# A change to a kernel

A Trainium2 kernel in raw Bass. Each change is traced through the code before it is run; then its result is given, and at the end why.

## The inputs

From the reference program:

~~~python
D_MODEL = 1024
BATCH = 1
SEQ = 512
DEPTH = 2
N_MIXERS = 2
HEAD_DIM = 128
N_MAIN_HEADS = 12
N_MEM_HEADS = 4
N_MEM = 256
INNER = (N_MAIN_HEADS + N_MEM_HEADS) * HEAD_DIM
MAIN_W = N_MAIN_HEADS * HEAD_DIM
MEM_W = N_MEM_HEADS * HEAD_DIM
RET_KEY_DIM = HEAD_DIM // 2
BLOCK_Q = 128
RET_CHUNK = 128
ROPE_BASE = 10000.0
EPS = 1e-6
NEG = -1e30
FOX_IN = 3 * MAIN_W + N_MAIN_HEADS + MEM_W + INNER
RET_IN = 2 * N_MAIN_HEADS * RET_KEY_DIM + MAIN_W + MEM_W + INNER
N_FOX = len(range(0, DEPTH, N_MIXERS))
N_RET = len(range(1, DEPTH, N_MIXERS))
DEPTH_2 = 1
GRID_W = 64
CTX_LEN = 256
D_HYENA = 512
D_GLA = D_MODEL - D_HYENA
GLA_HEADS = 4
GLA_DK = D_GLA // 2
GLA_DV = D_GLA
GLA_HEAD_DK = GLA_DK // GLA_HEADS
GLA_HEAD_DV = GLA_DV // GLA_HEADS
GATE_RANK = 16
GATE_NORMALIZER = 16.0
GLA_CHUNK = 64
SHORT_CONV = 3
FILTER_EMB = 33
FILTER_BANDS = (FILTER_EMB - 1) // 2
FILTER_HIDDEN = 64
FAST_DECAY_PCT = 0.3
SLOW_DECAY_PCT = 1.5
DECAY_TARGET = 1e-2
D_FF = 4 * D_MODEL
def setup_inputs(seed=0):
    out = dict(first_inputs(seed))
    for name, value in second_inputs(seed + 1).items():
        if name != "x":
            out[name + "_2"] = value
    return out
def setup_inputs(seed=0):
    import zlib
    import numpy as np
    out = dict(_drawn_inputs(seed))
    spreads = {}
    factors = {'mem_norm_g': 8.0,
     'ctx_2': 3.322,
     'c_ctx_2': 4.573,
     'conv_b_2': 4.389,
     'gk_w_fwd_2': 3.048,
     'gk_b_fwd_2': 8.0,
     'gk_w_bwd_2': 4.036,
     'gk_b_bwd_2': 8.0,
     'gla_norm_2': 8.0,
     'norm_mlp_2': 3.795}
    for name, (base, spread) in spreads.items():
        noise = np.random.default_rng([zlib.crc32(name.encode()), seed]).standard_normal(out[name].shape)
        drawn = base * np.exp(spread * noise) if base else spread * noise
        out[name] = __import__('jax').numpy.asarray(drawn.astype(out[name].dtype))
    for name, factor in factors.items():
        out[name] = (out[name] * factor).astype(out[name].dtype)
    return out
~~~

## The kernel

This version passes the check below. Parts that the changes do not touch are left out, as marked.

~~~python
import math
from contextlib import ExitStack
import numpy as np
import concourse.bass as bass
from concourse import mybir
ALU = mybir.AluOpType
ACT = mybir.ActivationFunctionType
AX = mybir.AxisListType
F32 = mybir.dt.float32
F32R = mybir.dt.float32r
BF16 = mybir.dt.bfloat16
U32 = mybir.dt.uint32
KB = 1024
BASE = 16640
NRAW, NW = 5, 3
T = 512
# ... lines 17 to 97 left out
PLAN = weight_plan()
S_TILES = [u for u, w in enumerate(w for w in PLAN if w[0] != "ada") if w[0] == "s"]
# ... lines 100 to 106 left out
        self.at, self.complete = {}, False
# ... lines 108 to 117 left out
    def also(self, *name):
        self.marks.at[name] = self, self.n
# ... lines 120 to 124 left out
    def wait_ge(self, *marks):
        for m in marks:
            if m and self.seen.get(m[0], 0) < m[1]:
                self.seen[m[0]] = m[1]
                self.eng.wait_ge(m[0].sem, m[1])
class Tally:
    def wait_ge(self, *a):
        pass
    def then_inc(self, *a):
        pass
# ... lines 135 to 138 left out
def nothing(*a):
    pass
class Feed:
    def __init__(self, split=nothing, ada=nothing, fold=nothing, load=nothing):
# ... lines 143 to 145 left out
    def split_next(self):
        if self.i >= len(PLAN):
# ... lines 148 to 150 left out
        kind, g, k, _ = PLAN[i]
# ... lines 152 to 169 left out
    def take(self):
        u = self.taken
        self.taken += 1
        while self.made <= u + 2 and self.split_next():
            pass
        self.fold_until(u)
        return u
    def unit(self, beside=None):
        self.take()
        if beside:
            beside()
        self.take()
def low_by_dve(l, tile):
    n = 16 * l + (tile - 11 if tile >= 12 else 5 + tile)
    return n % 3 == 0 or (l, tile) == (1, 11)
def program(nc, a, out):
    with ExitStack() as stack:
        build(nc, a, out, stack)
def build(nc, a, out, stack):
    done = Marks()
    signals = []
    def signal(name, by=1):
        s = Signal(done, stack.enter_context(nc.semaphore(name)), by)
        signals.append(s)
        return s
    def at(name, shape, kb, dt=F32, extra=0):
        return nc.alloc_sbuf_tensor_at(name, shape, dt, offset=BASE + int(kb * KB) + extra)
    by_pe, by_dve, by_act, by_pool = (signal(n) for n in ("tensor_done", "vector_done", "scalar_done", "gpsimd_done"))
    raw_in = [signal("raw_in%d" % i, 16) for i in range(NRAW)]
    x_in, par_in = [signal("x_in%d" % i, 16) for i in range(4)], signal("par_in", 16)
    mem_in = [signal("mem_in%d" % i, 16) for i in range(2)]
    swap_in = [signal("swap_in%d" % i, 16) for i in range(2)]
# ... lines 202 to 208 stand in the diff
    raw = at("raw", [128, NRAW, 1024], 0)
    wh = at("wh", [128, NW, 1024], 20, F32R)
    wl = at("wl", [128, NW, 1024], 32, F32R)
    X = at("X", [128, 8, T], 44)
    HH = at("HH", [128, 8, T], 60, F32R)
    HL = at("HL", [128, 8, T], 76, F32R)
    OH = at("OH", [128, 16, T], 92, F32R)
    OL = at("OL", [128, 16, T], 124, F32R)
    km = [at("km0", [128, 4, 256], 108), at("km1", [128, 4, 256], 156)]
    vm = [at("vm0", [128, 2, T], 112), at("vm1", [128, 2, T], 160)]
    ident = at("ident", [128, 128], 164)
    onesr = at("ones", [128, 128], 164.5, F32R)
    ones = onesr[:, :].bitcast(F32)
    mask = at("mask", [128, 128], 165)
    par = at("par", [128, NPAR], 165.5)
    o1 = 165.5 * KB + 4 * ((NPAR + 7) // 8 * 8)
    small = {}
    for n, w in (("eps", 8), ("sc", 8), ("scc", 8), ("mod", 48), ("modc", 16), ("gx", 8), ("gxc", 8), ("gx2", 8), ("gfx", 8),
                 ("mx", 8), ("nmx", 8), ("sum", 8), ("rs", 8), ("cq", 48), ("tq", 16)):
        small[n] = at(n, [128, w], 0, F32, int(o1))
        o1 += 4 * w
    assert o1 <= 167.5 * KB, o1
    eps, mod, modc = small["eps"], small["mod"], small["modc"]
    one = eps[:, 1:2]
    nmx, sm, rs = small["nmx"], small["sum"], small["rs"]
    gx, gxc, gx2, gfx = small["gx"], small["gxc"], small["gx2"], small["gfx"]
    rcol, chs, SH, col = small["tq"], small["tq"][:, 0:4], small["rs"], small["tq"]
    cq = small["cq"][:, :].rearrange("p (i h) -> p i h", i=4)
    ada_acc = [at("ada%d" % i, [128, 1024], o) for i, o in enumerate((140, 144, 201.5, 104))]
    C0 = 167.5
    T1, T2 = at("T1", [128, T], C0 + 30), at("T2", [128, T], C0 + 32)
    R = at("R", [128, T], C0 + 38)
    ACC = at("ACC", [128, T], C0 + 24)
    ACC2 = at("ACC2", [128, T], C0 + 22)
    MX = at("MX", [128, 8, 256], 148)
    MH, ML = at("MH", [128, 8, 256], 124, F32R), at("ML", [128, 8, 256], 132, F32R)
    maskf = at("maskf", [128, 128], 183.5)
    onesf = at("onesf", [128, 128], 184)
    RM = at("RM", [128, 1, 256], C0 + 8)
    Z0 = at("Z0", [128, T], 92, BF16)
    Kt, Qt = at("Kt", [128, 2, T], C0), at("Qt", [128, 2, T], C0 + 4)
    Vt, Zt = at("Vt", [128, 4, 256], C0 + 8), at("Zt", [128, 2, T], C0 + 12)
    Sc, PT = at("Sc", [128, 1280], C0 + 16), at("PT", [128, 1280], C0 + 21)
# ... lines 252 to 257 stand in the diff
    PL, VL = at("PL", [128, 1152], 52, F32R), at("VL", [128, 3, 256], 57, F32R)
    sums = nc.dram_tensor("sums_dram", (12, T), F32, kind="Internal").ap()
    RS = at("RS", [128, T], C0 + 2)
    QR, KR = at("QR", [128, T], C0), at("KR", [128, T], C0 + 4)
    PT2 = [PT, at("PTodd", [128, 1280], 156)]
    RQH, RKH = at("RQH", [128, T], 44, F32R), at("RKH", [128, T], 46, F32R)
    RQL, RKL = at("RQL", [128, T], C0, F32R), at("RKL", [128, T], C0 + 4, F32R)
    RVL = at("RVL", [128, 3, 256], 161, F32R)
    RPH = [at("RPH%d" % i, [128, 1152], 48 + 4.5 * i, F32R) for i in range(2)]
    RPL = [at("RPL0", [128, 1152], C0 + 21, F32R), at("RPL1", [128, 1152], 156, F32R)]
    kept_x = nc.dram_tensor("x_dram", (128, 8, T), F32, kind="Internal").ap()
    QX, KX = at("QX", [128, T], C0 + 6), at("KX", [128, T], C0 + 16)
    QS, KS_ = at("QS", [128, T], C0 + 18), at("KSw", [128, T], C0 + 26)
    DT = [at("D%d" % i, [128, T], C0 + 34 + 2 * i) for i in range(2)]
    SQ = at("SQ", [128, T], C0 + 28)
    COS, SIN = at("COS", [128, T], 144), at("SIN", [128, T], 146)
    UR, US = at("UR", [128, 4, T], C0), at("US", [128, 4, T], C0 + 8)
    FW = at("FW", [128, 3, 128], C0 + 18)
    FO, FH, EN = at("FO", [128, 1024], 156), at("FH", [128, T], 160), at("EN", [128, T], 162)
    FA, FZ, DEL = at("FA", [128, T], C0 + 26), at("FZ", [128, T], C0 + 34), at("DEL", [128, T], C0 + 36)
    A1 = at("A1", [128, T], C0 + 16)
    FTH, FTL = at("FTH", [128, 4, 2, 256], 124, F32R), at("FTL", [128, 4, 2, 256], 132, F32R)
    FTR, IT = at("FTR", [128, 4, 2, 256], 60), at("IT", [128, 2, 2, T], 132)
    URH, USH = at("URH", [128, 4, T], 68, F32R), at("USH", [128, 4, T], 84, F32R)
    URL, USL = at("URL", [128, 4, T], C0, F32R), at("USL", [128, 4, T], C0 + 8, F32R)
    KS = at("KS", [128, 8, T], 140)
    CX = at("CX", [128, 8, 256], 92)
    UT = at("UT", [128, 4, T], 156)
    UKH, UKL = at("UKH", [128, 4, T], C0 + 16, F32R), at("UKL", [128, 4, T], 108, F32R)
    X1 = at("X1", [128, 2, T], C0 + 26)
    R2 = at("R2", [128, T], C0 + 20)
    X0 = at("X0", [128, 4, T], 100)
    Y = at("Y", [128, 8, T], C0)
# ... lines 291 to 296 left out
    OG, LG = at("OG", [128, 4, T], C0), at("LG", [128, 2, 4, 256], C0 + 8)
    KC, VC = at("KC", [128, 2, 256], C0 + 16), at("VC", [128, 2, T], C0 + 18)
    LC, GC = at("LC", [128, 2, 2, 256], C0 + 22), at("GC", [128, 256], C0 + 26)
    MS = at("MS", [128, 6, 128], C0 + 34)
    T3 = at("T3", [128, T], C0 + 28)
# ... lines 302 to 308 left out
    KEC = [at("KEC%d" % d, [128, 2, 128], C0 + 28 + d) for d in range(2)]
# ... lines 310 to 312 left out
    FIRST_UP = [i for i, w in enumerate(PLAN) if w[1] == "up"][0]
    E = [at("E%d" % j, [128, T], C0 + 34 + 2 * j) for j in range(2)]
    WS = at("WS", [128, 2, 1024], 156)
    SH_, SL_ = at("SH", [128, NS, 1024], C0, F32R), at("SL", [128, NS, 1024], C0 + 12, F32R)
    XW, XS = at("XW", [128, 8, T], 140), [at("XS%d" % n, [128, 2, 2, 256], C0 + 26 + 8 * n) for n in range(2)]
    XSH, XSL = at("XSH", [128, 2, 4, 2, 256], 124, F32R), at("XSL", [128, 2, 4, 2, 256], 140, F32R)
    PS = at("PS", [128, 4, 256], C0 + 26)
# ... lines 320 to 330 left out
    def gate_columns(u):
        return wh[:, u % NW, :].rearrange("p (k n) -> p k n", k=8)
    def gate_rows(i):
        return raw[:, i % NRAW, :].rearrange("p (k n) -> p k n", k=8)[:, :, 0:32]
# ... lines 335 to 353 left out
    def tensor(pe):
        free = {i: () for i in range(8)}
        def mm(dst, w, x, start, stop):
            return pe.eng.matmul(dst, w, x, start=start, stop=stop, skip_group_check=True)
# ... lines 358 to 366 left out
        feed = Feed(fold=fold)
        def halves_of(u, n):
            q = u % NW
            return (wh[:, q, :].rearrange("p (k n) -> p k n", k=n), wl[:, q, :].rearrange("p (k n) -> p k n", k=n))
        def features(tag, xh, xl, kts, first, last, banks, u, hi=nothing, lo=nothing, by_k=False, hooks=None, kh=0, keep=False):
            w = halves_of(u, 4)
            if by_k:
                for k in range(4):
                    kk = kts[k]
                    for nt in range(2):
                        b, c = banks[nt], slice(128 * nt, 128 * nt + 128)
                        s0 = first and k == 0
                        pe.wait_ge(done("high", u), hi(kk), *(free[b] if s0 else ()))
                        mm(bank[b], w[0][:, k, c], xh[:, kk, :], s0, False)
                        pe.wait_ge(done("low", u))
                        mm(bank[b], w[1][:, k, c], xh[:, kk, :], False, False)
                    for nt in range(2):
                        b, c = banks[nt], slice(128 * nt, 128 * nt + 128)
                        pe.wait_ge(lo(kk))
                        i = mm(bank[b], w[0][:, k, c], xl[:, kk, :], False, last and k == 3)
# ... lines 387 to 389 left out
            for nt in range(0 if by_k else 2):
                b, c = banks[nt], slice(128 * nt, 128 * nt + 128)
                for k in range(4):
                    kk = kts[k]
                    s0 = first and k == 0
                    pe.wait_ge(done("high", u), hi(kk), *(free[b] if s0 else ()))
                    mm(bank[b], w[0][:, k, c], xh[:, kk, :], s0, False)
                    pe.wait_ge(lo(kk))
                    mm(bank[b], w[0][:, k, c], xl[:, kk, :], False, False)
# ... lines 399 to 401 left out
                for k in range(4):
                    i = mm(bank[b], w[1][:, k, c], xh[:, kts[k], :], False, last and k == 3)
# ... lines 404 to 414 left out
        def tokens(tag, xh, xl, n, kh, banks, u, lo=nothing, keep=False):
            w = halves_of(u, 4)
            for t in range(n):
                b = banks[t // 2]
                o = bank[b][:, 256 * (t % 2):256 * (t % 2) + 256]
                for k in range(4):
                    kk = 4 * kh + k
                    s0 = kh == 0 and k == 0
                    ha, la = xh[:, kk, 128 * t:128 * t + 128], xl[:, kk, 128 * t:128 * t + 128]
                    pe.wait_ge(done("high", u), done("low", u), lo(kk), *(free[b] if s0 else ()))
                    mm(o, ha, w[0][:, k, :], s0 and t % 2 == 0, False)
                    mm(o, la, w[0][:, k, :], False, False)
                    i = mm(o, ha, w[1][:, k, :], False, kh == 1 and k == 3)
                i.then_inc(*by_pe("unit", tag, t // 2))
            if not keep:
                by_pe.also("w free", u)
            if kh:
                for j in range(len(banks)):
                    free[banks[j]] = (done("kept", tag, j),)
        def unit_f(tag, banks=(0, 1), hi=nothing, lo=nothing, by_k=0, beside=None, hooks=None):
            for kh in range(2):
                features(tag, HH, HL, range(4 * kh, 4 * kh + 4), kh == 0, kh == 1, banks, feed.take(), hi, lo,
                         by_k > kh, hooks, kh)
                if kh == 0 and beside:
                    beside()
        def unit_t(tag, beside=None):
            for kh in range(2):
# ... lines 442 to 464 stand in the diff
            free[b] = (done("kept", tag, 0),)
        def scales(tag, acc, n):
            pe.wait_ge(done("squared", tag), done("ones"), *free[6])
            mm(bank[6][:, 0:n], ones[:, :], acc[:, 0:n], True, True).then_inc(*by_pe("sum", tag))
            free[6] = (done("sum kept", tag),)
            pe.wait_ge(*free[7])
            for t in range(n // 128):
                i = mm(bank[7][:, t:t + 1], acc[:, 128 * t:128 * t + 128], ones[:, 0:1], t == 0, t == n // 128 - 1)
            i.then_inc(*by_pe("sum col", tag))
            free[7] = (done("sum col kept", tag),)
        def mem_keys(l, j, b, beside=None):
            for kh in range(2):
                u = feed.take()
                w = halves_of(u, 4)
                for nt in range(2):
                    o, c = bank[b][:, 256 * nt:256 * nt + 256], slice(128 * nt, 128 * nt + 128)
                    for k in range(4):
                        kk = 4 * kh + k
                        s0 = kh == 0 and k == 0
                        pe.wait_ge(done("high", u), done("h", "mem", kk), *(free[b] if s0 else ()))
                        mm(o, w[0][:, k, c], MH[:, kk, :], s0 and nt == 0, False)
                        pe.wait_ge(done("l", "mem", kk))
                        mm(o, w[0][:, k, c], ML[:, kk, :], False, False)
                    pe.wait_ge(done("low", u))
                    for k in range(4):
                        i = mm(o, w[1][:, k, c], MH[:, 4 * kh + k, :], False, kh == 1 and k == 3)
# ... lines 491 to 498 left out
        def mem_scores(l, h):
            pe.wait_ge(done("q", ("qm", 2 * l + h // 2), h % 2), done("kept", ("km", l, h // 2), 0))
            for i in range(4):
                b = 2 + i // 2
                pe.wait_ge(*free[b])
                mm(bank[b][:, 256 * (i % 2):256 * (i % 2) + 256], Qt[:, h % 2, 128 * i:128 * i + 128], km[l][:, h, :],
                   i % 2 == 0, i % 2 == 1).then_inc(*by_pe("m scored", l, h, i))
            for i in range(2):
                free[2 + i] = (done("m exp", l, h, 2 * i + 1),)
        def mem_turn(l, h):
            pe.wait_ge(done("m probs", l, h))
            for j in range(2):
                b = (4, 7)[j]
                pe.wait_ge(*free[b])
                for i in range(4):
                    e = turn(bank[b][:, 128 * i:128 * i + 128], S4[:, i, 128 * j:128 * j + 128])
                e.then_inc(*by_pe("m turned", l, h, j))
                free[b] = (done("m pt", l, h, j),)
        def mem_attend(l, h):
            pe.wait_ge(done("kept", ("vm", l, h // 2), 0), *free[5])
            for j in range(2):
                pe.wait_ge(done("m pt", l, h, j))
                e = mm(bank[5], vm[l][:, j, 128 * h:128 * h + 128], PT[:, T * j:T * j + T], j == 0, j == 1)
            e.then_inc(*by_pe("m out", l, h))
            free[5] = (done("z used", l, 12 + h),)
        pe.wait_ge(done("zeros"))
        for n in range(18):
# ... lines 526 to 532 stand in the diff
        mem_keys(0, 1, 3)
        scales("mem", ACC2, 256)
        unit_f(("zm", 0))
        mem_scores(0, 0)
        mem_values(0, 0, 5)
        mem_values(0, 1, 6)
        mem_turn(0, 0)
        mem_scores(0, 1)
        mem_keys(1, 0, 6)
        mem_attend(0, 0)
        unit_f(("qm", 1))
        mem_turn(0, 1)
        mem_scores(0, 2)
        mem_keys(1, 1, 6)
        mem_attend(0, 1)
        mem_values(1, 0, 7)
        unit_f(("zm", 1))
        mem_turn(0, 2)
        mem_scores(0, 3)
        mem_values(1, 1, 6)
        mem_attend(0, 2)
        pe.wait_ge(done("gates summed"), *free[6])
        for i in range(4):
            e = turn(bank[6][:, 128 * i:128 * i + 128], CT[:, 128 * i:128 * i + 128])
        e.then_inc(*by_pe("gates turned"))
        free[6] = (done("cq"),)
        def fox_scores(h):
# ... lines 560 to 619 left out
        def project_out(l, steps, last_sum=nothing):
            for n in range(4):
                for q, k in enumerate(out_order(l, n)):
                    u = feed.take()
                    pe.wait_ge(*(done("l", "o", l, kk) for kk in range(k, k + 4)))
                    features(("out", l, n), OH, OL, range(k, k + 4), q == 0, q == 3, (0, 1), u, kh=q,
                             hooks=[nothing, nothing, last_sum, nothing] if (l, n, q) == (1, 0, 1) else None)
# ... lines 627 to 720 left out
        def phases(tag, x_cos, x_sin, ft, banks, which=range(4)):
            for n in which:
                (xh, xl), cs, k0 = ((x_cos, 0, 0), (x_cos, 0, 2), (x_sin, 1, 0), (x_sin, 1, 2))[n]
                b, c = banks[n], slice(128 * ft, 128 * ft + 128)
                pe.wait_ge(done("dft high", 1), *free[b])
                for k in (k0, k0 + 1):
                    mm(bank[b], FTH[:, k, cs, c], xh[:, k, :], k == k0, False)
                    mm(bank[b], FTH[:, k, cs, c], xl[:, k, :], False, False)
                pe.wait_ge(done("dft low"))
                for k in (k0, k0 + 1):
                    i = mm(bank[b], FTL[:, k, cs, c], xh[:, k, :], False, k == k0 + 1)
# ... lines 732 to 737 left out
        free[6] = (done("sum kept", "x2"),)
        pe.wait_ge(done("squared", "x2 gf"), *free[7])
        mm(bank[7], ones[:, :], ACC2[:, :], True, True).then_inc(*by_pe("sum", "x2 gf"))
        free[7] = (done("sum kept", "x2 gf"),)
# ... lines 742 to 751 left out
        free[4] = (done("even sum kept"),)
# ... lines 753 to 774 left out
        free[4] = (done("sum kept", "ctx"),)
# ... lines 776 to 796 left out
        slot_gates("latent", u, HH, HL, T, 4)
        slot_gates("latent ctx", u, CH, CL, 256, 5, *hi_lo("ctx"))
# ... lines 799 to 808 left out
        def both_k(kh):
            u = feed.take()
            features(("gk", 0), HH, HL, range(4 * kh, 4 * kh + 4), kh == 0, kh == 1, (0, 1), u, kh=kh, keep=True)
            tokens(("kc", 0), CH, CL, 2, kh, (4,), u, lambda k: done("l", "ctx", k))
        def both_v(half, kh):
            u = feed.take()
            tokens(("gv", half), HH, HL, 4, kh, (0, 1), u, keep=True)
# ... lines 816 to 944 left out
        out2(1, 0, [nothing, lambda: gla_sum(1, (2, 3)), nothing, nothing])
        out2(2, 0)
        for n, kh in OUT2[3:]:
            out2(n, kh, [nothing, first_shift, nothing, nothing] if (n, kh) == (3, 1) else None)
# ... lines 949 to 956 left out
        unit_f(("up", 0), (0, 1), *hi_lo("x3"), hooks=[nothing, first_tiles, first_scale, nothing])
        def seven(u):
            for kh in range(2):
# ... lines 960 to 966 left out
                def of_x(j, h):
                    return [x[:, 4 * kh + 2 * j:4 * kh + 2 * j + 2, 256 * h:256 * h + 256] for x in (HH, HL)]
# ... lines 969 to 1027 left out
    def vector(dve):
        eng = dve.eng
        tt, ts = eng.tensor_tensor, eng.tensor_scalar
        now = {"q read": None, "s read": None, "pt read": None, "nmx free": None, "z read": None, "v read": None}
        ada_last, ada_free, silu = {}, {}, []
        def stt(dst, x, s, y, op0, op1):
            return eng.scalar_tensor_tensor(out=dst, in0=x, scalar=s, in1=y, op0=op0, op1=op1)
        count = [0]
        def turn(*name):
            count[0] += 1
            turns[name] = count[0]
            return temp(*name)
        def temp_used(*name):
            by_dve.also("temp", turns[name])
        def split(i, u):
            if PLAN[i][0] == "s":
                v, q = S_AT[u], u % NW
                w, c = blocks(raw[:, i % NRAW, :]), blocks(psum[:, 6:8, :].rearrange("p b c -> p (b c)"))
                s = WS[:, v % 2, :].rearrange("p (s q c) -> p s q c", s=4, q=2)
                dve.wait_ge(done("copied", u), done("sums low", S_TILES[v - 2]) if v > 1 else done("l", "f", 0, 1))
                tt(s[:, 0:2, :, :], c[:, 0, :, :, :].rearrange("p q i c -> p i q c"), w[:, :, :, 1, :],
                   ALU.subtract).then_inc(*by_dve())
                dve.wait_ge(by_dve.last())
                tt(s[:, 2, :, :], c[:, 1, :, 1, :], s[:, 0, :, :], ALU.add).then_inc(*by_dve())
                dve.wait_ge(by_dve.last())
                tt(s[:, 3, :, :], c[:, 1, :, 0, :], s[:, 2, :, :], ALU.subtract).then_inc(*by_dve("summed", i))
                dve.wait_ge(done("high", u))
# ... lines 1055 to 1060 stand in the diff
                tt(wl[:, q, :], raw[:, i % NRAW, :], wh[:, q, :].bitcast(F32), ALU.subtract).then_inc(*by_dve("low", u))
                by_dve.also("raw free", i)
        def ada(i, g, k):
            for n, acc in enumerate(ada_targets(g)):
                c, x = (small["sc"], small["scc"])[n], raw[:, i % NRAW, :]
                if k == 0:
                    dve.wait_ge(done("raw", i), *silu, ada_free.get(acc))
                    ts(ada_acc[acc][:, :], x, c[:, 0:1], None, ALU.mult).then_inc(*by_dve())
                else:
                    dve.wait_ge(done("raw", i), ada_last[acc])
                    stt(ada_acc[acc][:, :], x, c[:, k:k + 1], ada_acc[acc][:, :], ALU.mult, ALU.add).then_inc(*by_dve())
                ada_last[acc] = by_dve.last()
                if k == 7:
                    by_dve.also("ada", g, n)
            by_dve.also("raw free", i)
        def fold(acc, g, n, h):
            dst = (mod, modc)[n][:, 8 * g:8 * g + 8]
            dve.wait_ge(done("ada turned", g, n, h))
            eng.tensor_reduce(dst[:, 4 * h:4 * h + 4], bank[6 + h].rearrange("p (j q) -> p j q", j=4), AX.X,
                              ALU.add).then_inc(*by_dve("ada summed", g, n, h))
            ada_free[acc] = done("ada turned", g, n, h)
            if h:
                dve.wait_ge(by_dve.last())
                tt(dst, dst, P("bada", 8 * g, 8), ALU.add).then_inc(*by_dve("ada done", g, n))
        feed = Feed(split, ada, fold)
        def add_square(tag, k, n, first=False, last=False, acc=ACC, free=None):
            q = turn("square", tag, k)
# ... lines 1088 to 1097 left out
        def scaled_low(tag, k, src, g, xh, xl):
            dve.wait_ge(done("h", tag, k))
            stt(xl[:, k, :], src[:, k, :], g, xh[:, k, :].bitcast(F32), ALU.mult, ALU.subtract).then_inc(*by_dve("l", tag, k))
# ... lines 1101 to 1148 left out
        def mem_attend(l, h):
            now["pt read"] = done("m out", l, h)
            tag = ("zm", 2 * l + h // 2)
            finish(l, 12 + h, done("m out", l, h), Zt[:, h % 2, :], done("gated", tag, h % 2), 5)
        def mem_keep(l, j, b):
            dve.wait_ge(done("unit", ("km", l, j), 0), done("scale", "mem"))
            tt(km[l][:, 2 * j:2 * j + 2, :], bank[b].rearrange("p (n t) -> p n t", n=2),
               RM[:, 0:1, :].to_broadcast([128, 2, 256]), ALU.mult).then_inc(*by_dve("kept", ("km", l, j), 0))
        eng.memset(eps[:, 0:1], 1e-6).then_inc(*by_dve())
        eng.memset(one, 1.0).then_inc(*by_dve("eps"))
        eng.memset(Z0[:, :], 0.0).then_inc(*by_dve("zeros"))
        feed.split_next()
        for k in range(8):
            scaled_low("x0", k, X, P("g0", k), HH, HL)
        dve.wait_ge(done("consts"))
        eng.tensor_copy(onesr[:, :], onesf[:, :]).then_inc(*by_dve("ones"))
        feed.split_next()
        feed.take()
        for k in range(8):
            add_square("x0", k, T, k == 0, k == 7)
        for kh in range(2):
            for k in range(4 * kh, 4 * kh + 4):
                scaled_low("mem", k, MX, P("gm", k), MH, ML)
            feed.take()
        for kh in range(2):
            feed.take()
            for k in range(4 * kh, 4 * kh + 4):
# ... lines 1176 to 1184 stand in the diff
        mem_keep(0, 0, 2)
        mem_keep(0, 1, 3)
        for n, d in (("c", small["sc"]), ("cc", small["scc"])):
            dve.wait_ge(done("silu", n))
            ts(d[:, :], d[:, :], 1.0, 0.5, ALU.add, ALU.mult).then_inc(*by_dve())
            dve.wait_ge(by_dve.last())
            tt(d[:, :], d[:, :], P(n, 0, 8), ALU.mult).then_inc(*by_dve())
            silu.append(by_dve.last())
        eng.tensor_copy(mask[:, :], maskf[:, :]).then_inc(*by_dve("masks"))
        feed.unit()
        for j in range(2):
            gate_in(("zm", 0), j, Zt[:, j, :], R, "x0")
        mem_begin(0, 0)
        feed.unit()
        mem_end(0, 0)
        dve.wait_ge(done("gate log"), gate_min)
        tt(CB[:, :], CT[:, :], CB[:, :], ALU.subtract).then_inc(*by_dve())
        dve.wait_ge(by_dve.last())
        eng.tensor_tensor_scan(CT[:, :], ones[:, 0:1].to_broadcast([128, T]), CB[:, :], 0.0, ALU.mult,
                               ALU.add).then_inc(*by_dve("gates summed"))
        feed.unit()
        mem_turn(0, 0)
        mem_scores(0, 1)
        feed.unit()
        mem_keep(1, 0, 6)
        mem_attend(0, 0)
        feed.take()
        for j in range(2):
            store_q(("qm", 1), j, R, "x0")
# ... lines 1214 to 1221 left out
        for j in range(2):
            gate_in(("zm", 1), j, Zt[:, j, :], R, "x0")
# ... lines 1224 to 1229 left out
        ts(CT[:, :], CT[:, :], -1.0, None, ALU.mult).then_inc(*by_dve("sums"))
# ... lines 1231 to 1268 left out
        for p in range(6):
# ... lines 1270 to 1280 left out
            for j in range(2):
                store_q(("fq", p), j, R, "x0")
# ... lines 1283 to 1297 left out
            for j in range(2):
                gate_in(("fz", p), j, Zt[:, j, :], R, "x0")
# ... lines 1300 to 1304 left out
        def project_out(l, steps):
            tag = ("x1", "x2")[l]
            free = done("sum col", ("x0", "x1")[l])
            def add_up(n, j):
# ... lines 1309 to 1311 left out
                if l == 0:
                    scaled_low("x1", t, X, P("g1", t), HH, HL)
# ... lines 1314 to 1463 left out
        def taps_low(t):
            for n, (x, xh, xl) in enumerate(((UR, URH, URL), (US, USH, USL))):
                dve.wait_ge(done(("sum high", "difference high")[n], t), done(("taps sum", "taps difference")[n], t))
                tt(xl[:, t, :], x[:, t, :], xh[:, t, :].bitcast(F32), ALU.subtract).then_inc(*by_dve("taps low", t))
# ... lines 1468 to 1498 left out
        def normed(tag, src, gain, scale, n, bias, xh, xl):
            def low(k):
                t = temp("normed", tag, k)
                dve.wait_ge(done("h", tag, k), done("even sum") if tag == "x2" and k > 3 else None)
                stt(xl[:, k, 0:n], t[:, 0:n], bias[:, k:k + 1], xh[:, k, 0:n].bitcast(F32), ALU.add,
# ... lines 1504 to 1523 left out
        normed("x2", X, gfx, R2, T, mod, HH, HL)
# ... lines 1525 to 1651 left out
        eng.tensor_copy(kT[:, 1, :], bank[1]).then_inc(*by_dve("kept", ("gk", 0), 1))
# ... lines 1653 to 1761 left out
        def out2_keep(n):
            for j in range(2):
# ... lines 1764 to 1770 left out
                scaled_low("x3", t, X, gx2[:, t:t + 1], HH, HL)
# ... lines 1772 to 1784 left out
        def norm_half(ks, kh):
            def low(k):
                dve.wait_ge(done("h", "x4", k))
                stt(HL[:, k, :], bank[4 + k % 2], mod[:, 24 + k:25 + k], HH[:, k, :].bitcast(F32), ALU.add,
# ... lines 1789 to 1808 left out
        def x_whole(kh):
            for k in range(4 * kh, 4 * kh + 4):
                dve.wait_ge(done("h", "x4", k), done("l", "x4", k))
                tt(XW[:, k, :], HH[:, k, :].bitcast(F32), HL[:, k, :].bitcast(F32), ALU.add).then_inc(*by_dve("x whole", k))
# ... lines 1813 to 1897 left out
    def scalar(act):
# ... lines 1899 to 1904 left out
        def split(i, u):
            act.wait_ge(done("raw", i), done("w free", u - NW) if u >= NW else None)
            if PLAN[i][0] == "g":
                copy(gate_columns(u)[:, :, 0:32], gate_rows(i)).then_inc(*by_act("high", u))
                return
            if PLAN[i][0] == "s":
                v = S_AT[u]
                act.wait_ge(done("low", S_TILES[v - 1]) if v else done("l", "x4", 7))
                copy(psum[:, 6:8, :].rearrange("p b c -> p (b c)"), raw[:, i % NRAW, :]).then_inc(*by_act("copied", u))
            copy(wh[:, u % NW, :], raw[:, i % NRAW, :]).then_inc(*by_act("high", u))
            if PLAN[i][0] == "s":
                act.wait_ge(done("summed", i), done("w free", S_TILES[v - NS]) if v >= NS else None)
                copy(SH_[:, v % NS, :], WS[:, v % 2, :]).then_inc(*by_act("sums high", u))
        feed = Feed(split)
        def scaled_high(tag, k, src, g, xh, *marks):
            act.wait_ge(*marks)
            fn(xh[:, k, :], src[:, k, :], ACT.Copy, scale=g).then_inc(*by_act("h", tag, k))
# ... lines 1922 to 1929 left out
        def scales(tag, n, dst, c, free=None):
# ... lines 1931 to 1963 left out
            now["s read"] = done("m turned", l, h, 1)
        def finish(l, tile):
            t = temp("out", l, tile)
            act.wait_ge(done("z used", l, tile))
            copy(OH[:, tile, :], t[:, :]).then_inc(*by_act("h", "o", l, tile))
        def mem_attend(l, h):
            now["pt read"] = done("m out", l, h)
            finish(l, 12 + h)
        def mem_values(l, j, b, taken=0):
            for _ in range(taken, 2):
                feed.take()
            act.wait_ge(done("unit", ("vm", l, j), 0), done("scale col", "mem"))
            for t in range(2):
                fn(vm[l][:, t, 256 * j:256 * j + 256], bank[b][:, 256 * t:256 * t + 256], ACT.Copy,
                   scale=rcol[:, t:t + 1]).then_inc(*by_act("kept", ("vm", l, j), 0))
        feed.split_next()
        for k in range(8):
            scaled_high("x0", k, X, P("g0", k), HH, done("x in", k // 2), done("par"))
        feed.split_next()
        feed.take()
        for k in range(8):
            square("x0", k, X[:, k, :], T, done("x in", k // 2))
        for kh in range(2):
            feed.take()
            for k in range(4 * kh, 4 * kh + 4):
                scaled_high("mem", k, MX, P("gm", k), MH, done("mem in", kh))
        feed.unit()
# ... lines 1991 to 1997 stand in the diff
        m = by_act.last()
        for n, d in (("c", small["sc"]), ("cc", small["scc"])):
            fn(d[:, :], P(n, 0, 8), ACT.Tanh, scale=0.5).then_inc(*by_act("silu", n))
        feed.unit()
        act.wait_ge(m, done("eps"))
        fn(CB[:, :], CB[:, :], ACT.Ln, bias=one).then_inc(*by_act("gate log"))
        for j in range(2):
            tanh_kept(("zm", 0), j, Zt[:, j, :])
        feed.take()
        mem_begin(0, 0)
        mem_values(0, 0, 5, 1)
        mem_values(0, 1, 6)
        mem_turn(0, 0)
        mem_begin(0, 1)
        feed.unit()
        mem_attend(0, 0)
        feed.unit()
        mem_turn(0, 1)
        mem_begin(0, 2)
        feed.unit()
        mem_attend(0, 1)
        mem_values(1, 0, 7)
        feed.unit()
        for j in range(2):
            tanh_kept(("zm", 1), j, Zt[:, j, :])
        mem_turn(0, 2)
        mem_begin(0, 3)
# ... lines 2025 to 2044 left out
        for p in range(6):
# ... lines 2046 to 2063 left out
            for t in range(4):
                act.wait_ge(done("unit", ("fv", p), t // 2), done("scale col", "x0"), now["v read"])
# ... lines 2066 to 2075 left out
        def project_out(l, steps):
# ... lines 2077 to 2082 left out
            for n in range(4):
# ... lines 2084 to 2087 left out
                for j in range(2 if l == 0 else 0):
                    scaled_high("x1", 2 * n + j, X, P("g1", 2 * n + j), HH, done("kept", ("out", 0, n), j),
# ... lines 2090 to 2210 left out
        def normed_high(tag, n, bias, xh):
            for k in range(8):
                t = temp("normed", tag, k)
                act.wait_ge(done("normed", tag, k), done("even sum") if tag == "x2" and k > 3 else None)
                fn(xh[:, k, 0:n], t[:, 0:n], ACT.Identity, bias=bias[:, k:k + 1]).then_inc(*by_act("h", tag, k))
# ... lines 2216 to 2223 left out
        normed_high("x2", T, mod, HH)
# ... lines 2225 to 2370 left out
        def out2_keep(n):
            for j in range(2):
# ... lines 2373 to 2377 left out
                scaled_high("x3", t, X, gx2[:, t:t + 1], HH, m)
# ... lines 2379 to 2389 left out
        def norm_high(ks):
            for k in ks:
                act.wait_ge(done("x4", k))
                fn(HH[:, k, :], bank[4 + k % 2], ACT.Identity, bias=mod[:, 24 + k:25 + k]).then_inc(*by_act("h", "x4", k))
# ... lines 2394 to 2436 left out
        def down(g, n):
# ... lines 2438 to 2441 left out
            for j in range(2):
# ... lines 2443 to 2450 left out
                elif g == 7:
# ... lines 2452 to 2466 left out
        for t in (0, 2):
            act.wait_ge(done("final", t, 1))
            eng.dma_start(out[:, t, 512:1024], XT[:, t, 512:1024]).then_inc(*stored_too("stored too"))
    def gpsimd(pool):
        tt = pool.eng.tensor_tensor
        def split(i, u):
            if u not in DVE_LOW and u not in S_AT:
                q = u % NW
                pool.wait_ge(done("high", u))
                if PLAN[i][0] == "g":
                    w = gate_columns(u)
                    tt(w[:, :, 32:64], gate_rows(i), w[:, :, 0:32].bitcast(F32), ALU.subtract).then_inc(*by_pool("low", u))
                    by_pool.also("raw free", i)
                    return
                tt(wl[:, q, :], raw[:, i % NRAW, :], wh[:, q, :].bitcast(F32), ALU.subtract).then_inc(*by_pool("low", u))
                by_pool.also("raw free", i)
            if PLAN[i][0] == "s":
# ... lines 2484 to 2486 left out
        feed = Feed(split)
# ... lines 2488 to 2493 left out
        def units(n):
            for _ in range(n):
                feed.unit()
# ... lines 2497 to 2499 left out
        units(1)
# ... lines 2501 to 2504 left out
        units(6)
        finish(0, 12)
        units(2)
        finish(0, 13)
        units(3)
# ... lines 2510 to 2515 left out
        for p in range(6):
            units(1)
# ... lines 2518 to 2520 left out
            units(1)
# ... lines 2522 to 2526 left out
            units(2)
# ... lines 2528 to 2534 left out
        units(2)
# ... lines 2536 to 2552 left out
        units(5)
# ... lines 2554 to 2566 left out
        units(1)
        feed.split_next()
        product(1)
        units(2)
# ... lines 2571 to 2576 left out
        units(2)
# ... lines 2578 to 2590 left out
        units(1)
# ... lines 2592 to 2596 left out
        units(1)
# ... lines 2598 to 2615 left out
            if step[0] == "up":
                up(step[1])
            else:
                feed.take()
    def sync(sp):
        dma = sp.eng.dma_start
        def load(i):
            if i < len(PLAN):
                s = i % NRAW
                sp.wait_ge(done("raw free", i - NRAW) if i >= NRAW else None)
                dma(raw[:, s, :], a["wst"][i]).then_inc(*raw_in[s]("raw", i))
        feed = Feed(load=load)
        def units(n):
            for _ in range(n):
                feed.unit()
        dma(par[:, :], a["par"]).then_inc(*par_in("par"))
        load(0)
        for i in range(4):
            dma(X[:, 2 * i:2 * i + 2, :], a["xT"][:, 2 * i:2 * i + 2, :]).then_inc(*x_in[i]("x in", i))
        load(1)
        load(2)
        for i, t in enumerate((ident, onesf, maskf)):
            dma(t[:, :], a["cst"][:, 128 * i:128 * i + 128]).then_inc(*cst_in("consts"))
        for i in range(2):
            dma(MX[:, 4 * i:4 * i + 4, :], a["memT"][:, 4 * i:4 * i + 4, :]).then_inc(*mem_in[i]("mem in", i))
        load(3)
        load(4)
# ... lines 2643 to 2649 stand in the diff
            if h < 12:
                sp.wait_ge(done("sums kept"), done("f shifted", h - 1, 1) if h else done("gates summed"),
                           done("masked", h - 1) if h else None)
                dma(CB[:, :], sums[h:h + 1, :].to_broadcast([128, T])).then_inc(*cb_in("cb", h))
        load_c(0)
        for p in range(6):
            units(2)
            load_c(2 * p + 1)
            units(1)
            feed.unit((lambda: load_c(12)) if p == 5 else None)
            if p < 5:
                load_c(2 * p + 2)
        sp.wait_ge(done("f scored", 11, 1))
        for i in range(2):
            dma(X[:, 2 * i:2 * i + 2, :], a["xT"][:, 2 * i:2 * i + 2, :]).then_inc(*x_in[i]("x again", i))
        def keep_x(i):
            n = 2 if i < 3 else 1
            sp.wait_ge(done("kept", ("out", 0, i), n - 1))
            dma(kept_x[:, 2 * i:2 * i + n, :], X[:, 2 * i:2 * i + n, :]).then_inc(*x_out[i]("x kept", i))
        def bring_x(i):
            n = 2 if i < 3 else 1
            sp.wait_ge(done("x kept", i))
            dma(X[:, 2 * i:2 * i + n, :], kept_x[:, 2 * i:2 * i + n, :]).then_inc(*x_in[i]("x back", i))
        for n in range(16):
            feed.take()
            if n == 1:
                sp.wait_ge(done("f out", 11))
                for i in (2, 3):
                    dma(X[:, 2 * i:2 * i + 2, :], a["xT"][:, 2 * i:2 * i + 2, :]).then_inc(*x_in[i]("x again", i))
            if n in (5, 9, 13):
                keep_x(n // 4 - 1)
        sp.wait_ge(done("unit", ("out", 0, 3), 1))
        dma(COS[:, :], a["rot"][:, 0:T]).then_inc(*rot_in("rotation"))
        dma(SIN[:, :], a["rot"][:, T:2 * T]).then_inc(*rot_in("rotation"))
        keep_x(3)
        units(4)
        def load_d(h):
            if h < 12:
                sp.wait_ge(done("r pt", h - 2, 2) if h > 1 else done("kept", ("out", 0, 3), 1))
                dma(DT[h % 2][:, :], a["dec"][h]).then_inc(*decay_in[h % 2]("decay", h))
        for h in range(2):
            load_d(h)
        for p in range(6):
            feed.unit()
            sp.wait_ge(done("kept", ("rqk", p), 0), done("m turned", 1, 3, 1), done("rk", p - 1) if p else None)
            for b in range(4):
                o, i = 32 * b, 32 * (b ^ 1)
                dma(QS[o:o + 32, :], QX[i:i + 32, :]).then_inc(*swap_in[0]("q swapped", p))
            sp.wait_ge(done("kept", ("rqk", p), 1))
            for b in range(4):
                o, i = 32 * b, 32 * (b ^ 1)
                dma(KS_[o:o + 32, :], KX[i:i + 32, :]).then_inc(*swap_in[1]("k swapped", p))
# ... lines 2702 to 2705 left out
        sp.wait_ge(done("r pt", 11, 2), done("r scored", 5, 2, 1), done("rk", 5))
        dma(FW[:, :, :], a["fw"]).then_inc(*filter_in("filter"))
        dma(FZ[:, :], a["fz"][:, 0:T]).then_inc(*filter_in("filter"))
        dma(DEL[:, :], a["fz"][:, T:2 * T]).then_inc(*del_in("del"))
        bring_x(0)
        for i in range(16):
            feed.take()
            if i == 3:
                sp.wait_ge(done("r out", 10))
                bring_x(1)
            if i in (5, 7):
                sp.wait_ge(done("r out", 11))
                bring_x((i - 1) // 2)
            if i == 1:
                sp.wait_ge(done("r out", 11))
                dma(FO[:, :], a["fo"]).then_inc(*decay_in[0]("fo"))
            if i == 9:
                dma(FTR[:, :, :, :], a["dft"]).then_inc(*dft_in("dft"))
        sp.wait_ge(done("unit", ("out", 1, 3), 1))
        dma(CX[:, :, :], a["ctxT"]).then_inc(*cx_in("cx"))
        feed.split_next()
        units(6)
        sp.wait_ge(done("spectrum", "u", 1, 3))
        dma(IT[:, :, :, :], a["idft"]).then_inc(*idft_in("idft"))
        feed.split_next()
        units(2)
        sp.wait_ge(done("inverse", 3), done("normed", "ctx", 7), done("sum", "ctx"))
        dma(GW[:, :, :], a["gkw"]).then_inc(*gk_in("gk"))
        dma(MS[:, :, :], a["masks"]).then_inc(*masks_in("masks in"))
        feed.take()
        units(4)
        sp.wait_ge(done("within", 0, 1, 0), done("within", 0, 1, 1))
        for i in range(2):
            dma(RW[:, i, :], a["wst"][FIRST_UP + i]).then_inc(*rows_in("first rows", i))
        for n in OUT2:
            feed.take()
        units(1)
        units(31)
        for half in range(2):
            for t in (1, 3) if half else range(4):
                sp.wait_ge(done("final", t, half))
                dma(out[:, t, 512 * half:512 * half + 512], XT[:, t, 512 * half:512 * half + 512]).then_inc(*stored("stored"))
        sp.wait_ge(done("stored"), done("stored too"))
# ... lines 2749 to 2752 left out
    done.complete = True
# ... lines 2754 to 2769 left out
def constants():
# ... lines 2771 to 2799 left out
    lo, hi = math.log(1e-2) / 1.5, math.log(1e-2) / 0.3
    delta = np.abs(np.linspace(lo, hi, T, dtype=f32))
# ... lines 2802 to 2806 left out
def layout(x):
# ... lines 2808 to 2838 left out
    for i, (kind, w, k, cols) in enumerate(plan):
        if kind in ("w", "s"):
            width = 256 // len(cols)
            block = np.concatenate([mats[w][128 * k:128 * k + 512, c:c + width] for c in cols], 1)
            wst[i] = block.reshape(4, 128, 256).transpose(1, 0, 2).reshape(128, 1024)
        elif kind == "ada":
# ... lines 2845 to 2875 left out
~~~

## The check

Each version is built for the chip and then run in the instruction-level simulator with its race detector on. The run must end, and the outputs must be finite and agree with the reference within bounds. A version can fail by a data race, a semaphore race, a deadlock, NaN or inf, wrong values, a read of memory that it has not written, or a refusal by the build. The simulator fills memory that was never written with NaN and refuses most reads of bytes that still belong to an earlier tile.

## Change 1, to the kernel above

~~~diff
--- before.py
+++ after.py
@@ -202,7 +202,7 @@
     decay_in = [signal("decay_in%d" % i, 16) for i in range(2)]
     (cst_in, rot_in, filter_in, del_in, dft_in, cx_in, gk_in, masks_in, idft_in, cb_in) = (
         signal(n + "_in", 16) for n in ("cst", "rot", "filter", "del", "dft", "cx", "gk", "masks", "idft", "cb"))
-    rows_in, stored, stored_too = signal("rows_in", 16), signal("stored", 16), signal("stored_too", 16)
+    low_in, rows_in, stored, stored_too = signal("low_in", 16), signal("rows_in", 16), signal("stored", 16), signal("stored_too", 16)
     x_out = [signal("x_out%d" % i, 16) for i in range(4)]
     psum = stack.enter_context(nc.psum_tensor("banks", [128, 8, 512], F32))
     bank = [psum[:, i, :] for i in range(8)]
@@ -252,6 +252,7 @@
     S4 = Sc[:, 0:1024].rearrange("p (i m) -> p i m", i=4)
     CB, CT = at("CB", [128, T], C0 + 26), at("CT", [128, T], C0 + 28)
     CM = at("CM", [128, T], C0 + 28)
+    CT_LOW = at("CT_LOW", [12, T], C0 + 28)
     QH, KH = at("QH", [128, 2, T], 44, F32R), at("KH", [128, 2, T], 48, F32R)
     QL, KL = at("QL", [128, 2, T], C0 + 4, F32R), at("KL", [128, 2, T], C0, F32R)
     VH, PH = at("VH", [128, 3, 256], C0 + 8, F32R), at("PH", [128, 1280], C0 + 21, F32R)
@@ -442,23 +443,12 @@
                 tokens(tag, HH, HL, 4, kh, (0, 1), feed.take())
                 if kh == 0 and beside:
                     beside()
-        def slot_128(tag, u, xh, xl, n, b, hi=nothing, lo=nothing):
-            w = halves_of(u, 8)
-            for k in range(8):
-                pe.wait_ge(done("high", u), hi(k), *free[b])
-                mm(bank[b][:, 0:n], w[0][:, k, :], xh[:, k, 0:n], k == 0, False)
-                pe.wait_ge(lo(k))
-                mm(bank[b][:, 0:n], w[0][:, k, :], xl[:, k, 0:n], False, False)
-                pe.wait_ge(done("low", u))
-                i = mm(bank[b][:, 0:n], w[1][:, k, :], xh[:, k, 0:n], False, k == 7)
-            i.then_inc(*by_pe("unit", tag, 0))
-            free[b] = (done("kept", tag, 0),)
-        def slot_gates(tag, u, xh, xl, n, b, hi=nothing, lo=nothing):
+        def slot_gates(tag, u, xh, xl, n, b, hi=nothing, lo=nothing, width=64):
             w = halves_of(u, 8)[0]
             pe.wait_ge(done("high", u), done("low", u))
             for k in range(8):
                 pe.wait_ge(hi(k), *free[b])
-                mm(bank[b][0:64, 0:n], w[:, k, 0:64], xh[:, k, 0:n], k == 0, False)
+                mm(bank[b][0:width, 0:n], w[:, k, 0:width], xh[:, k, 0:n], k == 0, False)
                 pe.wait_ge(lo(k))
                 i = mm(bank[b][0:32, 0:n], w[:, k, 0:32], xl[:, k, 0:n], False, k == 7)
             i.then_inc(*by_pe("unit", tag, 0))
@@ -526,7 +516,7 @@
             mm(bank[7], Z0[:, 0:128], Z0[:, :], True, True)
         feed.split_next()
         feed.split_next()
-        slot_128("forget", feed.take(), HH, HL, T, 4, lambda k: done("h", "x0", k), lambda k: done("l", "x0", k))
+        slot_gates("forget", feed.take(), HH, HL, T, 4, lambda k: done("h", "x0", k), lambda k: done("l", "x0", k), 128)
         by_pe.also("w free", 0)
         unit_f(("qm", 0))
         mem_keys(0, 0, 2, lambda: scales("x0", ACC, T))
@@ -1055,6 +1045,11 @@
                 tt(wl[:, q, :], psum[:, 6:8, :].rearrange("p b c -> p (b c)"), wh[:, q, :].bitcast(F32),
                    ALU.subtract).then_inc(*by_dve("low", u))
                 by_dve.also("raw free", i)
+            elif PLAN[i][0] == "f":
+                w = gate_columns(u)
+                dve.wait_ge(done("high", u))
+                tt(w[:, :, 32:64], gate_rows(i), w[:, :, 0:32].bitcast(F32), ALU.subtract).then_inc(*by_dve("low", u))
+                by_dve.also("raw free", i)
             elif u in DVE_LOW:
                 q = u % NW
                 dve.wait_ge(done("high", u), done("w free", u - NW) if u >= NW else None)
@@ -1176,9 +1171,11 @@
                 add_square("mem", k, 256, k == 0, k == 7, ACC2)
         for j in range(2):
             store_q(("qm", 0), j, R, "x0")
-        feed.unit()
         dve.wait_ge(done("unit", "forget", 0), done("scale", "x0"))
         tt(CT[:, :], bank[4], R[:, :], ALU.mult).then_inc(*by_dve("kept", "forget", 0))
+        feed.unit()
+        dve.wait_ge(done("logits low"), done("kept", "forget", 0))
+        tt(CT[0:12, :], CT[0:12, :], CT_LOW[:, :], ALU.add).then_inc(*by_dve("logits"))
         dve.wait_ge(done("gate abs"))
         ts(CT[:, :], CT[:, :], P("bf"), 0.0, ALU.add, ALU.min).then_inc(*by_dve("gate min"))
         gate_min = by_dve.last()
@@ -1991,7 +1988,7 @@
         scales("x0", T, R[:, :], 2)
         feed.unit()
         scales("mem", 256, RM[:, 0, :], 0)
-        act.wait_ge(done("kept", "forget", 0))
+        act.wait_ge(done("logits"))
         fn(CB[:, :], CT[:, :], ACT.Abs, bias=P("bf")).then_inc(*by_act("gate abs"))
         act.wait_ge(by_act.last())
         fn(CB[:, :], CB[:, :], ACT.Exp, scale=-1.0).then_inc(*by_act())
@@ -2643,7 +2640,10 @@
         feed.split_next()
         feed.split_next()
         feed.take()
-        units(12)
+        units(3)
+        sp.wait_ge(done("kept", "forget", 0))
+        dma(CT_LOW[:, :], CT[32:44, :]).then_inc(*low_in("logits low"))
+        units(9)
         sp.wait_ge(done("sums"))
         dma(sums, CT[0:12, :]).then_inc(*stored("sums kept"))
         def load_c(h):
~~~

### Trace

1. The hunks, in order.
 - Signals: adds `low_in`, step 16.
 - Buffers: adds `CT_LOW`, [12, T] F32, at C0 + 28.
 - Tensor helpers: removes `slot_128`; `slot_gates` gains `width=64`, applied to the first matmul of each k.
 - Tensor program: "forget" now goes through `slot_gates` with width 128, bank 4, unit 0.
 - Vector split: a branch for kind "f" writes columns 32:64 of each 128-column block of `wh`.
 - Vector program: the bank 4 evacuation moves ahead of `feed.unit()`; an add of `CT_LOW` into `CT[0:12]` follows, marked "logits".
 - Scalar: the wait becomes `done("logits")`.
 - Sync: `units(12)` becomes `units(3)`, a DMA `CT_LOW <- CT[32:44]`, then `units(9)`.

2. Removed waits of `slot_128`. They were high, hi(k), free[4], lo(k) and low. `slot_gates` waits high and low once up front, then `hi(k), *free[b]` and `lo(k)`. It ends with the same "unit" increment. Its last line stands outside the diff; the context of `slot_128` shows free set to ("kept", tag, 0). Nothing is lost.

3. Weight slot for unit 0. Scalar's split has special paths for "g" and "s" only, so an "f" slot gets the full copy `copy(wh[:, u % NW, :], raw...)`, all 1024 columns. Vector waits `done("high", u)` and then overwrites columns 32:64 with raw minus high of columns 0:32. Output [128, 8, 32] equals both input shapes. PE waits on "low" before reading. Write-after-write and read-after-write are both closed by these two marks.

4. Does the "low" mark have one owner? The gpsimd split writes `wl` and marks "low" if u is in neither `DVE_LOW` nor `S_AT`. The definition of `DVE_LOW` and the "f" entry of `weight_plan` are left out. The early vector `feed.split_next()` fits a vector-owned unit 0, but the printed lines do not prove it.

5. PSUM bank 4. At k=0 the width-128 matmul has start=True over partitions 0..127, all four quadrants. The `xl` matmul writes 0:32 with start False, so it adds to set bits. The Trainium skill's PSUM page says a start clears bits over the bank and the quadrants written, and here it does so once only. For k=1..7 both add. Rows 0..31 end as high·xh + high·xl, and rows 32..63 as low·xh. Rows 64..127 hold whatever those columns hold, but are written. The vector read of all 128 rows of `bank[4]` touches no unwritten element. Rows 0..11 lack low·xh, which sits at rows 32..43, so it must be moved and added.

6. Progress of sync. Before the added wait it makes 1 + 6 = 7 takes. Vector before its `logits low` wait makes 1 (x0), 2 (mem), 2 (second mem loop) and 2 (`feed.unit()`), also 7. `made <= u + 2` at u=6 brings both to unit 8. Can sync be held by a raw slot that vector frees only later? The load callback reuses slots freed by splits up to that point, and the part of `Feed` giving the exact lead is left out, but the counts match. Scalar's split of unit 8 needs `w free` of unit 5, released by PE in `mem_keys(0, 1, 3)`, which does not depend on logits. "kept forget" needs only "unit forget" and "scale x0"; the latter needs PE's sum inside `mem_keys(0, 0, 2, ...)`. No cycle shows.

7. DMA legality and order. Source rows 32..43 and destination rows 0..11 are plain partition ranges in dim 0, 2048 contiguous bytes each, SBUF to SBUF, both F32. Sync waits on `done("kept", "forget", 0)`, incremented by the vector multiply that writes `CT`. The DMA is therefore ordered after that write. `low_in` carries a single DMA, so its 16 cannot be filled by another transfer. Vector waits `done("logits low")`, the full completion. Scalar waits "logits", and vector's following `ts` waits "gate abs". No unordered pair is left.

8. Where does `CT_LOW` live? `CT` is `at("CT", [128, T], C0 + 28)`: kb = 195.5, 2048 bytes on partitions 0..127. `CT_LOW` is `at("CT_LOW", [12, T], C0 + 28)`: the same kb, the same 2048 bytes, on partitions 0..11. No extra offset is passed and `at` computes the address from kb alone. So `CT_LOW[:, :]` and `CT[0:12, :]` are identical bytes.

9. Follow one element, head 3, column t. After the multiply, `CT[3, t]` = H (the main logit, scaled by R) and `CT[35, t]` = L (the correction from weight low parts). The DMA writes `CT_LOW[3, t]` = L, which is `CT[3, t]` = L. H is gone. Then `tt(CT[0:12], CT[0:12], CT_LOW, add)` reads L for both operands and stores 2L. The intended value was H + L. This holds for heads 0..11 and all 512 columns, on every schedule.

10. Is H recoverable anywhere? `bank[4]` still has it, but nothing reads it again. Scalar's Abs reads `CT` after "logits", and the vector min uses `CT` plus `P("bf")`. `sums` and `cq` are then made from the result of its cumulative scan. So all forget gates are computed from about bf alone, independent of token. L is only the rounding residue of the weights, orders of magnitude below H. The values stay finite, since exp(-|x|) and ln(1+·) are bounded here.

11. Vector operand rules: `CT[0:12]` and `CT_LOW` both start at partition 0, so quadrants agree. An in-place add over exactly identical bytes is no partial overlap. Would reading written bytes under another name be refused? The kernel aliases names with `at` throughout (`CT` with `CM`), and these bytes were freshly written by the DMA.

12. Weighing: the certain fault is the alias, which destroys the high logits before the add and leaves 2L in their place. It is ordered, so no race; it is finite, so no NaN. A double owner of "low" stays an unseen possibility. The forecast is wrong values, through forget-gate decays that ignore the input.

Verdict before the run: it gives wrong values (chance of passing: 4 in 100).

### Result

The version read memory that it had not written, or went out of bounds.

~~~text
RuntimeError: Attempt to read data for sbuf tensor CT_103 (id: 60) accessed memory that's potentially conflicting with
  - CT_LOW_105 (line 196, 
~~~

## Trying a fix

Step 8 found it: `CT_LOW` shares the bytes of `CT` at C0 + 28. The message, cut after "line 196", refuses a read of `CT_103` over `CT_LOW_105`. A repair needs 2 KB free until "logits"; 96 is an attention tile of `OH`, filled only later.

~~~diff
--- before.py
+++ after.py
@@ -253,5 +253,5 @@
     CB, CT = at("CB", [128, T], C0 + 26), at("CT", [128, T], C0 + 28)
     CM = at("CM", [128, T], C0 + 28)
-    CT_LOW = at("CT_LOW", [12, T], C0 + 28)
+    CT_LOW = at("CT_LOW", [12, T], 96)
     QH, KH = at("QH", [128, 2, T], 44, F32R), at("KH", [128, 2, T], 48, F32R)
     QL, KL = at("QL", [128, 2, T], C0 + 4, F32R), at("KL", [128, 2, T], C0, F32R)
~~~

The DMA now leaves rows 0..11 of `CT` intact, so the add forms high plus low. Bytes 96 to 98 lie past `Z0` and below the accumulator at 104; `OH` tile 2 is written after vector work that follows the add. A left-out buffer or temporary could still sit there early, and step 4's unseen owner of the "low" mark of unit 0 remains, but both look unlikely. A pass is expected. Chance of passing: 87 in 100.

The patched version passed the check.

The run confirms that a separate place for `CT_LOW` lets the whole check pass; the patched version was not run on a chip. The patch cures the fault: the add now gets both products. It adds no wait and gives up no part of the change. Another idle `OH` tile, such as the one at 98, would likely serve as well. Step 4's question about "low" was not tested alone.

## Why change 1 failed

The rule that decides the case comes from the check's description and the message: most reads under one tensor's name of bytes last written under another's are refused. Before the change nothing wrote the rows of `CT` under a second name between the multiply by `R` and `ACT.Abs`, so each read found `CT` as the last writer. A chip would be harmed too (not run): by the code's arithmetic the add would form twice the low product and lose the main one.

The trace in hindsight. Steps 8 and 9 found the cause. Step 11 went wrong. It asked whether reading under another name would be refused and closed the question with "The kernel aliases names with `at` throughout (`CT` with `CM`), and these bytes were freshly written by the DMA." It was assumed that a fresh write under any name makes the bytes readable. The checker accepts a shared address where the last write before each read is under the name that is read, and here it was not. The check's description already pointed to a refusal before any output could be compared. Step 12's forecast of wrong values was therefore false: the refusal comes first.

Step 10's wrong gates describe what a machine without that check would compute; no run shows them. Step 4 left open a double owner of "low"; it was never a shown fault, and the patched version, which leaves that code alone, passes.

To carry over. When a new tensor is placed at a fixed address, list the tensors already on those bytes and which name wrote them last before each read. A DMA into an alias of live data both loses that data and makes this checker refuse most reads of those bytes under the old name.
